# A change to a kernel

A Trainium2 kernel in Tile. Each change is traced through the code before it is run; then its result is given, and at the end why.

## The inputs

From the reference program:

~~~python
D_MODEL = 1024
BATCH = 1
SEQ = 2048
DEPTH = 1
GRID_W = 64
CTX_LEN = 256
FOURIER_WIDTH = D_MODEL // 4
FOURIER_GROUPS = 4
FOURIER_GROUP_DIM = FOURIER_WIDTH // FOURIER_GROUPS
RET_WIDTH = D_MODEL - FOURIER_WIDTH
RET_HEADS = 6
RET_V_DIM = RET_WIDTH // RET_HEADS
RET_QK_DIM = RET_V_DIM // 2
RET_QK_WIDTH = RET_HEADS * RET_QK_DIM
RET_CHUNK = 128
ROPE_BASE = 10000.0
D_FF = -(-8 * D_MODEL // (3 * 256)) * 256
PROJ_WIDTH = FOURIER_WIDTH + 2 * RET_QK_WIDTH + 2 * RET_WIDTH
LN_EPS = 1e-6
DEEPNORM_ALPHA = (2.0 * DEPTH) ** 0.25
DEEPNORM_BETA = (8.0 * DEPTH) ** -0.25
kernel_name = "hymba_fnet_retnet_deepnorm_dit"
F32 = jnp.float32
_first_inputs = setup_inputs
_narrow_inputs = setup_inputs
~~~

The reference program's inputs, by name, type and shape:

~~~text
x: float32 [1, 2048, 1024]
c: float32 [1, 1024]
ctx: float32 [1, 256, 1024]
c_ctx: float32 [1024]
w_mod: float32 [1, 1024, 6144]
b_mod: float32 [1, 6144]
w_in: float32 [1, 1024, 2560]
w_out: float32 [1, 1024, 1024]
decay_fwd: float32 [1, 6]
decay_bwd: float32 [1, 6]
ln1_g: float32 [1, 1024]
ln1_b: float32 [1, 1024]
w_ffn_gate: float32 [1, 1024, 2816]
w_ffn_up: float32 [1, 1024, 2816]
w_ffn_down: float32 [1, 2816, 1024]
ln2_g: float32 [1, 1024]
ln2_b: float32 [1, 1024]
~~~

## The kernel

This version passes the check below. Parts that the changes do not touch are left out, as marked.

~~~python
from contextlib import ExitStack
import numpy as np
import concourse.bass as bass
import concourse.tile as tile
from concourse import bass_utils, mybir
from concourse._compat import with_exitstack
F32 = mybir.dt.float32
F16 = mybir.dt.float16
AF = mybir.ActivationFunctionType
ALU = mybir.AluOpType
PSUM = bass.MemoryType.PSUM
P = 128
D = 1024
KT = D // P
SEQ = 2048
CTX = 256
NT = SEQ // P
NB = 4
BT = SEQ // NB
DFF = 2816
NJ = DFF // P
FW = 256
HEADS = 6
QKW = 384
RW = 768
PAIRS = 3
EPS = 1e-6
ALPHA = 2.0**0.25
SW = 256.0
SU = 16.0
SH = 16.0
SZ = 16.0
ISU = 1.0 / (SW * SU)
def _constants():
    tok = np.arange(SEQ)
# ... lines 36 to 68 left out
def layer_kernel(ctx: ExitStack, tc: tile.TileContext, a, out):
    nc = tc.nc
    V, S, G, T, Q = nc.vector, nc.scalar, nc.gpsimd, nc.tensor, nc.sync
# ... lines 72 to 76 left out
    w_out = a["w_out"][0]
    wg_in = a["w_ffn_gate"][0]
    wu_in = a["w_ffn_up"][0]
    wd_in = a["w_ffn_down"][0]
    outv = out[0]
# ... lines 82 to 85 left out
    def mk(pool, shape, dt=F32, tag=None, bufs=1):
        return pool.tile(shape, dt, name=nm(tag), tag=tag, bufs=bufs)
    dram = ctx.enter_context(tc.tile_pool(name="dram", bufs=1, space=bass.MemoryType.DRAM))
    def dram_tile(shape, dt, s):
        return dram.tile(shape, dt, name=nm(s), tag=nm(s), bufs=1)
    cp = ctx.enter_context(tc.tile_pool(name="const", bufs=1))
    def const(shape, tag, dt=F32):
        return cp.tile(shape, dt, name=tag, tag=tag, bufs=1)
    ident = const([P, P], "ident")
    Q.dma_start(ident, a["ident"])
    ones = const([P, 1], "ones")
    V.memset(ones, 1.0)
# ... lines 98 to 103 left out
    Q.dma_start(brow, b_mod.rearrange("o (k p) -> (o k) p", p=P))
    def split(hi, lo, raw, scale=SW):
        S.activation(hi, raw, AF.Copy, scale=scale)
        V.scalar_tensor_tensor(lo, raw, scale, hi, ALU.mult, ALU.subtract)
    def mm3(o, sh, sl, mh, ml, first, last):
        T.matmul(o, sh, mh, start=first, stop=False)
        T.matmul(o, sh, ml, start=False, stop=False)
        T.matmul(o, sl, mh, start=False, stop=last)
    def stats(pool, tiles, n, eps=EPS):
        mv = mk(pool, [P, n, 2], tag="mv", bufs=2)
        for i, xt in enumerate(tiles):
            st = mk(pool, [P, 2, 6], tag="st", bufs=2)
            for hf in range(2):
                V.bn_stats(st[:, hf], xt[:, hf * 512 : hf * 512 + 512])
            V.bn_aggr(mv[:, i], st.rearrange("p a b -> p (a b)"))
        ve = mk(pool, [P, n], tag="ve", bufs=2)
        V.tensor_scalar_add(ve, mv[:, :, 1], eps)
        rstd = mk(pool, [P, n], tag="rstd", bufs=2)
        G.tensor_tensor(rstd, ve, mhalf[:, 0:n], ALU.pow)
        nmr = mk(pool, [P, n], tag="nmr", bufs=2)
        V.scalar_tensor_tensor(nmr, mv[:, :, 0], -1.0, rstd, ALU.mult, ALU.mult)
        return rstd, nmr
    es_a = ExitStack()
    pa = es_a.enter_context(tc.tile_pool(name="pa", bufs=1, space=PSUM))
    ca = es_a.enter_context(tc.tile_pool(name="consta", bufs=1))
    up = es_a.enter_context(tc.tile_pool(name="u", bufs=1))
    wp = es_a.enter_context(tc.tile_pool(name="wa", bufs=1))
    es_f = ExitStack()
    ftp = es_f.enter_context(tc.tile_pool(name="ft", bufs=1))
    es_s = ExitStack()
    sp = es_s.enter_context(tc.tile_pool(name="start", bufs=1))
    pc = mk(pa, [P, 512], tag="misc", bufs=2)
# ... lines 136 to 141 left out
    for i in range(2):
        V.tensor_scalar(bmod[:, :, :, i], pb_[:, :, i], SU, SU * i, ALU.mult, ALU.add)
    def gemv(pool, raw, v, cols, tag):
        acc = mk(pool, [P, cols], tag=tag, bufs=2)
        V.tensor_scalar_mul(acc, raw[:, 0], sil[:, v, 0:1])
        for k in range(1, KT):
            V.scalar_tensor_tensor(acc, raw[:, k], sil[:, v, k : k + 1], acc, ALU.mult, ALU.add)
        return acc
# ... lines 150 to 153 left out
    uhi = [up.tile([P, KT, BT], F16, name=f"uhi{b}", tag=f"uhi{b}", bufs=1) for b in range(NB)]
    ulo = [up.tile([P, KT, BT], F16, name=f"ulo{b}", tag=f"ulo{b}", bufs=1) for b in range(NB)]
    chi = up.tile([P, KT, CTX], F16, name="chi", tag="chi", bufs=1)
    clo = up.tile([P, KT, CTX], F16, name="clo", tag="clo", bufs=1)
    def normalise(pool, xt):
        rstd, nmr = stats(pool, [xt], 1)
        S.activation(xt, xt, AF.Identity, scale=rstd, bias=nmr)
    def u_part(pool, xs, hi, lo, s, k, tag, on_act):
        w = len(xs) * P
        pt = mk(pa, [P, 512], tag=tag, bufs=1)
        for i, xt in enumerate(xs):
# ... lines 165 to 167 left out
        if on_act:
            S.activation(u32, pt[:, :w], AF.Identity, scale=s[:, 1:2], bias=s[:, 0:1])
        else:
            V.tensor_scalar(u32, pt[:, :w], s[:, 1:2], s[:, 0:1], ALU.mult, ALU.add)
        G.tensor_tensor(lo, u32, hi, ALU.subtract)
    def w_units(tiles, tag, segs, n):
        def unit(k2):
            raw = mk(wp, [P, 2, 512], tag="raw", bufs=2)
            at = 0
            for c0, w in segs:
                Q.dma_start(raw[:, :, at : at + w], w_in[k2 * 2 * P : (k2 + 1) * 2 * P, c0 : c0 + w].rearrange("(k p) n -> p k n", p=P))
                at += w
            for i in range(2):
                t = mk(wp, [P, 2, n], F16, tag=tag, bufs=KT)
                split(t[:, 0], t[:, 1], raw[:, i, :n])
                tiles.append(t)
        return [lambda k2=k2: unit(k2) for k2 in range(KT // 2)]
    def proj(ps, hi, lo, w, k, first=0, last=KT - 1, cols=slice(None)):
        mm3(ps, hi, lo, w[:, 0, cols], w[:, 1, cols], k == first, k == last)
    def load_x(b):
        r = []
        for i in range(4):
            t = mk(sp, [P, D], tag="x", bufs=9)
            Q.dma_start(t, x_in[(b * 4 + i) * P : (b * 4 + i + 1) * P])
            r.append(t)
        return r
    xs = {b: load_x(b) for b in range(2)}
    wf = []
    for unit in w_units(wf, "wgf", [(0, FW)], FW):
        unit()
    for b in range(2):
        for t in xs[b]:
            normalise(sp, t)
    fts = [mk(ftp, [P, 16, P], tag=f"fT{j}") for j in range(2)]
    F_TAGS = (("proj", 2), ("s0", 1), ("proj", 2), ("s1", 1))
# ... lines 203 to 211 left out
        raw = mk(sp, [P, KT, 2, P], tag="wm", bufs=3)
# ... lines 213 to 233 left out
    rope = ca.tile([P, NT, P], F32, name="rope", tag="rope", bufs=1)
# ... lines 235 to 278 left out
    dT = ca.tile([P, 6, P], F32, name="dT", tag="dT", bufs=1)
# ... lines 280 to 286 left out
    fp = es_f.enter_context(tc.tile_pool(name="four", bufs=1, reuse_waits="tile"))
# ... lines 288 to 291 left out
    c1, c2, c3 = (float(np.cos(np.pi * i / 8)) for i in (1, 2, 3))
    add, sub, mul = ALU.add, ALU.subtract, ALU.mult
    def fourier(j):
# ... lines 295 to 299 left out
        ee = mk(fp, [P, 4, P], tag="fee")
        eo = mk(fp, [P, 4, P], tag="feo")
        V.tensor_tensor(ee, e[:, 0:4], e[:, 4:8], add)
        V.tensor_tensor(eo, e[:, 0:4], e[:, 4:8], sub)
        R = mk(fp, [P, 9, P], tag="fR")
        J = mk(fp, [P, 9, P], tag="fJ")
# ... lines 306 to 314 left out
        V.scalar_tensor_tensor(R[:, 2], f3[:, 2], c2, eo[:, 0], mul, add)
        V.scalar_tensor_tensor(R[:, 6], f3[:, 2], -c2, eo[:, 0], mul, add)
        V.scalar_tensor_tensor(J[:, 2], f3[:, 3], c2, eo[:, 2], mul, add)
        V.scalar_tensor_tensor(J[:, 6], f3[:, 3], c2, eo[:, 2], mul, sub)
        d = mk(fp, [P, 3, P], tag="fd")
        s = mk(fp, [P, 3, P], tag="fs")
        V.tensor_tensor(d, o[:, 1:4], o[:, 7:4:-1], sub)
        V.tensor_tensor(s, o[:, 1:4], o[:, 7:4:-1], add)
        V.scalar_tensor_tensor(q[:, 0], d[:, 1], c2, o[:, 0], mul, add)
# ... lines 324 to 342 left out
        Y = mk(fp, [P, 16, 256], tag="fY")
# ... lines 344 to 368 left out
    for j in range(2):
# ... lines 370 to 374 left out
        fourier(j)
    es_f.close()
    es_r = ExitStack()
    rt = es_r.enter_context(tc.tile_pool(name="ret", bufs=1, reuse_waits="tile"))
    rp = es_r.enter_context(tc.tile_pool(name="ret1", bufs=1, reuse_waits="tile"))
    rz = es_r.enter_context(tc.tile_pool(name="ret2", bufs=1, reuse_waits="tile"))
    q0, k0 = FW, FW + QKW
    v0, g0 = FW + 2 * QKW, FW + 2 * QKW + RW
    gate_rows = [dram_tile([1, D], F32, f"gate{i}") for i in range(2)]
    def mod_sum(c0, v):
        raw = mk(wp, [P, KT, P], tag="raw", bufs=2)
        Q.dma_start(raw, w_mod[:, c0 : c0 + P].rearrange("(k p) n -> p k n", p=P))
        return gemv(rp, raw, v, P, "macc")
    def ctx_cols(k):
        accs = [mod_sum(i * D + k * P, 1) for i in range(2)]
        pm = mk(pa, [P, 2], tag="zt", bufs=1)
        for i in range(2):
            T.matmul(pm[:, i : i + 1], accs[i], ones, start=True, stop=True)
        mod_cols(smod[1][k], pm, 0, k)
# ... lines 394 to 401 left out
        c0 = (2 + 3 * gi) * D + c * P
# ... lines 403 to 415 left out
    def keys(p, kh, vt):
        kz = mk(rp, [P, 2, 2, 64], tag="kz", bufs=2)
        V.tensor_tensor(
            kz,
            kh.rearrange("p (h o d) -> p h o d", h=2, o=1).broadcast_to([P, 2, 2, 64]),
            ze[:, 2 * p : 2 * p + 2].rearrange("p h (f o) -> p h f o", o=1).broadcast_to([P, 2, 2, 64]),
            ALU.mult,
        )
        kv = mk(pa, [P, 512], tag="misc", bufs=2)
        for h in range(2):
            T.matmul(kv[:, h * P : (h + 1) * P], kz[:, h].rearrange("p f d -> p (f d)"), vt[:, h * P : (h + 1) * P], start=True, stop=True)
        return kv
    class Pair:
# ... lines 429 to 432 left out
            self.ctx_done, self.arrived, self.scanned = False, -1, 0
        def wq_units(self):
            p = self.p
            return w_units(self.wq, "wq", [(q0 + p * P, P), (k0 + p * P, P), (v0 + p * 256, 256)], 512)
        def wg_units(self):
            return w_units(self.wg, "wgf", [(g0 + self.p * 256, 256)], 256)
        def slot(self, j):
            if j not in self.slots:
                self.slots[j] = mk(rt, [P, 256], tag=f"kvs{j}", bufs=1)
            return self.slots[j]
        def context(self):
            p, kvc = self.p, []
            for t in range(2):
                ps = mk(pa, [P, 512], tag="proj", bufs=2)
                ts_ = slice(t * P, (t + 1) * P)
                for k in range(KT):
                    proj(ps[:, 128:512], chi[:, k, ts_], clo[:, k, ts_], self.wq[k], k, cols=slice(128, 512))
                kvt = mk(rp, [P, 384], tag="ckv", bufs=1)
                S.activation(kvt, ps[:, 128:512], AF.Copy, scale=ISU)
                kvc.append(keys(p, kvt[:, 0:P], kvt[:, P:384]))
                if t == 0:
                    c0 = mk(rp, [P, 256], tag="kvc", bufs=1)
                    S.copy(c0, kvc[0][:, 0:256])
            for h in range(2):
                hs = slice(h * P, (h + 1) * P)
                gc = gch[:, 2 * p + h : 2 * p + h + 1]
                V.scalar_tensor_tensor(self.slot(0)[0:64, hs], c0[0:64, hs], gc[0:64], kvc[1][0:64, hs], ALU.mult, ALU.add)
# ... lines 460 to 539 left out
        def gate(self, t, c):
            b, tt = divmod(t, 4)
            ts_ = slice(tt * P, (tt + 1) * P)
            ps = mk(pa, [P, 512], tag="proj", bufs=2)
            for k in range(KT):
                proj(ps[:, 0:256], uhi[b][:, k, ts_], ulo[b][:, k, ts_], self.wg[k], k)
            c["sg", t] = mk(rz, [P, 256], tag="sg", bufs=8)
            S.activation(c["sg", t], ps[:, 0:256], AF.Silu, scale=ISU)
        def cross(self, two, c):
            if "z" not in c:
                c["z"] = mk(rz, [P, 4, 2, P], tag="z4", bufs=1)
            pc_ = mk(pa, [P, 2, 2, P], tag="misc", bufs=2)
            y = mk(rz, [P, 2, 2, P], tag="y", bufs=2)
            for i, t in enumerate(two):
                for h in range(2):
                    T.matmul(pc_[:, i, h], self.qxT[t][:, h], self.slots[t][:, h * P : (h + 1) * P], start=True, stop=True)
                V.tensor_tensor(y[:, i].rearrange("p h e -> p (h e)"), pc_[:, i].rearrange("p h e -> p (h e)"), self.yin[t], ALU.add)
            sq = mk(rz, [P, 4, P], tag="sq", bufs=1)
            S.activation(sq, y.rearrange("p c h e -> p (c h) e"), AF.Square)
            ss = mk(rz, [P, 4], tag="ss", bufs=2)
            V.reduce_sum(ss, sq, axis=mybir.AxisListType.X)
            V.tensor_scalar(ss, ss, 1.0 / (P * SZ * SZ), EPS / (SZ * SZ), ALU.mult, ALU.add)
            rs = mk(rz, [P, 4], tag="rs", bufs=2)
            G.tensor_tensor(rs, ss, mhalf, ALU.pow)
            for i, t in enumerate(two):
                for h in range(2):
                    i4 = i * 2 + h
                    V.scalar_tensor_tensor(c["z"][:, t % 4, h], y[:, i, h], rs[:, i4 : i4 + 1], c["sg", t][:, h * P : (h + 1) * P], ALU.mult, ALU.mult)
        def emit_z(self, b, c):
            for h in range(2):
                pz = mk(pa, [P, 4, P], tag="zt", bufs=1)
                for i in range(4):
                    T.transpose(pz[:, i], c["z"][:, i, h], ident)
                zT = mk(rz, [P, 4, 2, P], F16, tag="zT", bufs=2)
                S.copy(zT[:, :, 0], pz)
                V.tensor_tensor(zT[:, :, 1], pz, zT[:, :, 0], ALU.subtract)
                Q.dma_start(zsp[b][:, 2 + 2 * self.p + h], zT)
        def first_pass(self, side):
            prev = None
            for s in range(NT + 1):
                t = self.order[s] if s < NT else None
                quanta = self.project(t) if s < NT else iter(())
                next(quanta, None)
                next(quanta, None)
                if prev:
                    self.turn(*prev)
                next(quanta, None)
                if prev:
                    self.score(*prev)
                next(quanta, None)
                if s < NT:
                    c = {}
                    self.rotate(t, c)
                if prev:
                    self.inner(*prev)
                    self.arrived += 1
                    self.scans(2)
                prev = (t, c) if s < NT else None
                side(s)
            self.scans(NT)
        def second_pass(self, order, side):
            d = 0 if order[0] == 0 else 1
            prev = None
            for n in range(NB + 1):
                blk = order[n * 4 : n * 4 + 4]
                c = {}
                for i in range(4):
                    if blk:
                        self.gate(blk[i], c)
                    if i < 2:
                        for t in blk[2 * i : 2 * i + 2]:
                            self.scan1(d, t)
                        if prev:
                            self.cross(prev[0][2 * i : 2 * i + 2], prev[1])
                    side(n * 4 + i)
                if prev:
                    self.emit_z(prev[0][0] // 4, prev[1])
                prev = (blk, c)
    asc = list(range(NT))
    dsc = asc[::-1]
    orders = [(asc, dsc), (dsc, asc), (dsc, asc)]
    pairs = [Pair(p, orders[p][0]) for p in range(PAIRS)]
    rest = [lambda i=i, c=c: gate_row(i, c) for i in range(2) for c in range(KT)] + [lambda k=k: mod2_cols(k) for k in range(KT)]
    for unit in pairs[0].wq_units():
        unit()
    for p, pair in enumerate(pairs):
        wgu = pair.wg_units()
# ... lines 627 to 641 left out
        def side2(s):
            if s >= 2 and s % 2 == 0 and nxt:
                nxt.pop(0)()
            elif rest:
                rest.pop(0)()
        pair.first_pass(side1)
        while wgu:
            wgu.pop(0)()
        pair.second_pass(orders[p][1], side2)
    while rest:
        rest.pop(0)()
    es_r.close()
    es_a.close()
    A11, A12, S2, S3, A22, S1, S4 = range(7)
    def left(q, s):
        G.tensor_tensor(s[0], q[2], q[3], ALU.add)
        G.tensor_tensor(s[2], q[0], q[2], ALU.subtract)
        G.tensor_tensor(s[1], s[0], q[0], ALU.subtract)
        G.tensor_tensor(s[3], q[1], s[1], ALU.subtract)
        return [q[0], q[1], s[1], s[2], q[3], s[0], s[3]]
    def right(pool, q):
        t = [mk(pool, [P, 512], tag="wt", bufs=4) for _ in range(4)]
        G.tensor_tensor(t[0], q[1], q[0], ALU.subtract)
        G.tensor_tensor(t[1], q[3], t[0], ALU.subtract)
        G.tensor_tensor(t[2], q[3], q[1], ALU.subtract)
        G.tensor_tensor(t[3], q[2], t[1], ALU.subtract)
        ops = []
        for src in (q[0], q[2], t[1], t[2], t[3], t[0], q[3]):
            w = mk(pool, [P, 2, 512], F16, tag="ws", bufs=10)
            split(w[:, 0], w[:, 1], src)
            ops.append(w)
        return ops
    u2_d = dram_tile([P, 7, 4, 4, 2, P], F16, "u2")
    x1_d = [dram_tile([P, D], F32, "x1") for _ in range(NT)]
    es_c = ExitStack()
    ua = es_c.enter_context(tc.tile_pool(name="u2a", bufs=1, reuse_waits="tile"))
    u2 = [None, None]
    u2[1] = [ua.tile([P, 4, 4, 2, P], F16, name=f"u2a{o}", tag=f"u2a{o}", bufs=1) for o in range(7)]
    es_b = ExitStack()
    pb = es_b.enter_context(tc.tile_pool(name="pb", bufs=1, space=PSUM, reuse_waits="tile"))
    bl = es_b.enter_context(tc.tile_pool(name="bl", bufs=1, reuse_waits="tile"))
    bw = es_b.enter_context(tc.tile_pool(name="bw", bufs=1, reuse_waits="tile"))
    bx = es_b.enter_context(tc.tile_pool(name="bx", bufs=1, reuse_waits="tile"))
    bz = es_b.enter_context(tc.tile_pool(name="bz", bufs=1, reuse_waits="tile"))
    bs = es_b.enter_context(tc.tile_pool(name="bs", bufs=1, reuse_waits="tile"))
    bp = es_b.enter_context(tc.tile_pool(name="b", bufs=1, reuse_waits="tile"))
    def rows(pool, src, tag):
        t = mk(pool, [P, D], tag=tag)
        Q.dma_start(t, src.partition_broadcast(P))
        return t
    gt1 = rows(bp, gate_rows[0][0:1, :], "gt")
    wo = []
    for k in range(KT):
        raw = mk(bp, [P, D], tag="raw", bufs=2)
        Q.dma_start(raw, w_out[k * P : (k + 1) * P])
        V.tensor_tensor(raw, raw, gt1, ALU.mult)
        t = mk(bw, [P, 2, D], F16, tag="wo", bufs=KT)
        split(t[:, 0], t[:, 1], raw)
        wo.append(t)
    g1 = rows(bp, a["ln1_g"], "row0")
    b1 = rows(bp, a["ln1_b"], "row1")
    RS = SW * SZ
    def out_proj(t, between=None):
        b, i = divmod(t, 4)
        zt = mk(bz, [P, KT, 2, P], F16, tag="zt", bufs=4)
        Q.dma_start(zt, zsp[b][:, :, i])
        xr = mk(bx, [P, D], tag="xr", bufs=2)
        Q.dma_start(xr, x_in[t * P : (t + 1) * P])
        r = mk(bl, [P, D], tag="r", bufs=3)
        for hf in range(2):
            fs = slice(hf * 512, hf * 512 + 512)
            po = mk(pb, [P, 512], tag="po", bufs=4)
            for k in range(KT):
                mm3(po, zt[:, k, 0], zt[:, k, 1], wo[k][:, 0, fs], wo[k][:, 1, fs], k == 0, k == KT - 1)
            V.scalar_tensor_tensor(r[:, fs], xr[:, fs], ALPHA * RS, po, ALU.mult, ALU.add)
        if between:
            between()
        with tc.high_priority():
            rstd, nmr = stats(bl, [r], 1, EPS * RS * RS)
            S.activation(r, r, AF.Identity, scale=rstd, bias=nmr)
            V.tensor_tensor(r, r, g1, ALU.mult)
            V.tensor_tensor(r, r, b1, ALU.add)
            S.dma_start(x1_d[t], r)
            rstd, nmr = stats(bl, [r], 1)
            h = mk(bl, [P, D], tag="xh", bufs=4)
            S.activation(h, r, AF.Identity, scale=rstd, bias=nmr)
        return h
    def u2_part(sb, i, xh):
        q = mk(bl, [P, 4, 4, P], tag="q", bufs=1)
        for k in range(4):
            pt = mk(pb, [P, 2, 2, P], tag="tr", bufs=4)
            for c in range(2):
                for half in range(2):
                    kk = c * 4 + k
                    T.transpose(pt[:, c, half], xh[half][:, kk * P : (kk + 1) * P], ident)
            for c in range(2):
                s = smod2[c * 4 + k]
                dst = q.rearrange("p (f c) k t -> p c k f t", c=2)[:, c, k]
                if c:
                    S.activation(dst, pt[:, c], AF.Identity, scale=s[:, 1:2], bias=s[:, 0:1])
                else:
                    V.tensor_scalar(dst, pt[:, c], s[:, 1:2], s[:, 0:1], ALU.mult, ALU.add)
        sums = mk(bl, [P, 4, 4, P], tag="sums", bufs=1)
        ops = left([q[:, o] for o in range(4)], [sums[:, o] for o in range(4)])
        us = None if sb else mk(bs, [P, 7, 4, 2, P], F16, tag="us", bufs=1)
        for o, src in enumerate(ops):
            dst = u2[1][o][:, i] if sb else us[:, o]
            S.copy(dst[:, :, 0], src)
            (V if o in (2, 5) else G).tensor_tensor(dst[:, :, 1], src, dst[:, :, 0], ALU.subtract)
        if not sb:
            S.dma_start(u2_d[:, :, i], us)
    late = None
    for sb in (0, 1):
        for i in range(4):
            xh = [out_proj(sb * 8 + i)]
            xh.append(out_proj(sb * 8 + 4 + i, late))
            late = lambda a=(sb, i, xh): u2_part(*a)
    late()
    es_b.close()
    pcp = es_c.enter_context(tc.tile_pool(name="pc", bufs=1, space=PSUM, reuse_waits="tile"))
    cq = es_c.enter_context(tc.tile_pool(name="post", bufs=1, reuse_waits="tile"))
    ub = es_c.enter_context(tc.tile_pool(name="u2b", bufs=1, reuse_waits="tile"))
    cw = es_c.enter_context(tc.tile_pool(name="cw", bufs=1, reuse_waits="tile"))
    u2[0] = [None] * 7
    for o in range(6, -1, -1):
        u2[0][o] = ub.tile([P, 4, 4, 2, P], F16, name=f"u2b{o}", tag=f"u2b{o}", bufs=1)
    def weights(src, j):
        quads = []
        for c in range(4):
            raw = mk(cw, [P, 512], tag="raw", bufs=6)
            r0, c0 = (c // 2) * 512, (j + HJ * (c % 2)) * P
            Q.dma_start(raw.rearrange("p (k n) -> p k n", k=4), src[r0 : r0 + 512, c0 : c0 + P].rearrange("(k p) n -> p k n", p=P))
            quads.append(raw)
        return [t.rearrange("p s (k n) -> p s k n", k=4) for t in right(cw, quads)]
    HJ = NJ // 2
    h_d = [[dram_tile([P, HJ, 2, 512], F16, "h") for _ in range(7)] for _ in range(2)]
    wd_d = [dram_tile([P, HJ, 2, 512], F16, "wd") for _ in range(7)]
    w0 = weights(wg_in, 0)
    for o in range(7):
        Q.dma_start(u2[0][o], u2_d[:, o])
    gt2 = rows(cw, gate_rows[1][0:1, :], "gt")
    HS = SH * ISU
    for j in range(HJ):
        sg = [mk(cq, [P, 4, 512], tag="sg", bufs=2) for _ in range(2)]
        for gu, src in enumerate((wg_in, wu_in)):
            w = w0 if j == 0 and gu == 0 else weights(src, j)
            st = [{}, {}]
            def post(o, sb, ps):
                d = st[sb]
                def done(quad, src):
                    dst = sg[sb][:, quad]
                    if gu == 0:
                        V.tensor_tensor(dst, src, ps, ALU.add)
                        S.activation(dst, dst, AF.Silu, scale=ISU)
                    else:
                        c = mk(cq, [P, 512], tag="c", bufs=2)
                        V.tensor_tensor(c, src, ps, ALU.add)
                        V.scalar_tensor_tensor(dst, c, HS, dst, ALU.mult, ALU.mult)
                if o == 0:
                    d["p"] = mk(cq, [P, 512], tag="p", bufs=2)
                    S.copy(d["p"], ps)
                elif o == 1:
                    done(0, d["p"])
# ... lines 805 to 815 left out
                else:
                    done(1, d["a"])
            def prod(o, sb):
                ps = mk(pcp, [P, 512], tag="gu", bufs=8)
                pv = ps.rearrange("p (i t) -> p i t", i=4)
                for k in range(4):
                    mm3(pv, w[o][:, 0, k], w[o][:, 1, k], u2[sb][o][:, :, k, 0], u2[sb][o][:, :, k, 1], k == 0, k == 3)
                post(o, sb, ps)
# ... lines 824 to 827 left out
            else:
                for o in range(7):
                    for sb in range(2):
                        prod(o, sb)
        for sb in range(2):
            s = mk(cq, [P, 4, 512], tag="hs", bufs=1)
            ops = left([sg[sb][:, o] for o in range(4)], [s[:, o] for o in range(4)])
            for o, src in enumerate(ops):
                ht = mk(cq, [P, 2, 512], F16, tag="ht", bufs=4)
                S.copy(ht[:, 0], src)
                V.tensor_tensor(ht[:, 1], src, ht[:, 0], ALU.subtract)
                Q.dma_start(h_d[sb][o][:, j], ht)
        quads = []
        for c in range(4):
            raw = mk(cw, [P, 512], tag="raw", bufs=6)
            r0, c0 = (j + HJ * (c // 2)) * P, (c % 2) * 512
            Q.dma_start(raw, wd_in[r0 : r0 + P, c0 : c0 + 512])
            G.tensor_tensor(raw, raw, gt2[:, c0 : c0 + 512], ALU.mult)
            quads.append(raw)
        for o, t in enumerate(right(cw, quads)):
            Q.dma_start(wd_d[o][:, j], t)
    es_c.close()
    es_d = ExitStack()
    pd_ = es_d.enter_context(tc.tile_pool(name="pd", bufs=1, space=PSUM, reuse_waits="tile"))
    dq = es_d.enter_context(tc.tile_pool(name="d", bufs=1, reuse_waits="tile"))
    g2 = rows(dq, a["ln2_g"], "row0")
    b2 = rows(dq, a["ln2_b"], "row1")
    RS = SW * SH
    cuts = ((0, 4), (4, 8), (8, 11))
    def finish(t, c0, c1):
        x1 = mk(dq, [P, D], tag="x1", bufs=2)
        Q.dma_start(x1, x1_d[t])
        for hf, c in enumerate((c0, c1)):
            fs = slice(hf * 512, hf * 512 + 512)
            V.scalar_tensor_tensor(x1[:, fs], x1[:, fs], ALPHA * RS, c, ALU.mult, ALU.add)
        rstd, nmr = stats(dq, [x1], 1, EPS * RS * RS)
        S.activation(x1, x1, AF.Identity, scale=rstd, bias=nmr)
        V.tensor_tensor(x1, x1, g2, ALU.mult)
        V.tensor_tensor(x1, x1, b2, ALU.add)
        Q.dma_start(outv[t * P : (t + 1) * P], x1)
    st = [{} for _ in range(8)]
    for o in range(7):
        wt, ht = {}, {}
        for lo, hi in cuts:
            t = mk(dq, [P, hi - lo, 2, 512], F16, tag="wd", bufs=5)
            Q.dma_start(t, wd_d[o][:, lo:hi])
            for j in range(lo, hi):
                wt[j] = t[:, j - lo]
        for it in range(8):
            sb, i = divmod(it, 4)
            if i == 0:
                for lo, hi in cuts:
                    t = mk(dq, [P, hi - lo, 2, 512], F16, tag="h", bufs=8)
                    Q.dma_start(t, h_d[sb][o][:, lo:hi])
                    for j in range(lo, hi):
                        ht[j] = t[:, j - lo]
            ts_ = slice(i * P, (i + 1) * P)
            ps = mk(pd_, [P, 512], tag="pd", bufs=8)
            for j in range(HJ):
                mm3(ps, ht[j][:, 0, ts_], ht[j][:, 1, ts_], wt[j][:, 0], wt[j][:, 1], j == 0, j == HJ - 1)
            d = st[it]
            lo_t = sb * 8 + i
            if o < 4:
                nme = "pcab"[o]
                d[nme] = mk(dq, [P, 512], tag=nme, bufs=8)
                if o == 0:
                    S.copy(d[nme], ps)
                else:
                    V.tensor_tensor(d[nme], d["a" if o == 3 else "p"], ps, ALU.add)
            elif o == 4:
                V.tensor_tensor(d["p"], d["b"], ps, ALU.add)
            elif o == 5:
                V.tensor_tensor(d["b"], d["b"], ps, ALU.add)
                V.tensor_tensor(d["a"], d["a"], ps, ALU.add)
                finish(lo_t + 4, d["p"], d["b"])
            else:
                V.tensor_tensor(d["a"], d["a"], ps, ALU.add)
                finish(lo_t, d["c"], d["a"])
    es_d.close()
_INS = [
    "x", "c", "ctx", "c_ctx", "w_mod", "b_mod", "w_in", "w_out", "decay_fwd", "decay_bwd",
    "ln1_g", "ln1_b", "w_ffn_gate", "w_ffn_up", "w_ffn_down", "ln2_g", "ln2_b",
]
_OUTS = [((1, SEQ, D), "float32")]
def kernel(**inputs):
# ... lines 913 to 917 left out
    for name, v in given.items():
        arrays[f"in_{name}_dram"] = v
        args[name] = nc.dram_tensor(f"in_{name}_dram", v.shape, mybir.dt.from_np(v.dtype), kind="ExternalInput").ap()
    shape, dtype = _OUTS[0]
    out = nc.dram_tensor("out_0_dram", shape, mybir.dt.from_np(np.dtype(dtype)), kind="ExternalOutput").ap()
# ... lines 923 to 927 left out
~~~

## The check

Each version is built for the chip and then run in the instruction-level simulator with its race detector on. The run must end, and the outputs must be finite and agree with the reference within bounds. A version can fail by a data race, a semaphore race, a deadlock, NaN or inf, wrong values, a read of memory that it has not written, or a refusal by the build. The simulator fills memory that was never written with NaN and refuses most reads of bytes that still belong to an earlier tile. Tile gives a tile its slot at its first write; tiles of one tag take their slots in the order in which the code first writes them, while other ready work may be reordered; a deadlock over slots is found when the kernel is built. The race detector takes semaphore waits and drains, with what follows from them, as order. Queue order serves between TensorE's matmuls and transposes, except in the row-tile case below; on another engine it does not order a compute instruction's write after an earlier compute instruction's read, whatever the distance. It also counts as data races, when nothing orders them, two engines on one PSUM bank and 32-partition quadrant, reads included; two matmuls from different row tiles of one tiling mode into one bank and quadrant; and two Pool instructions in which different Q7 cores both read or both write the same 16 partitions, the cores being counted from each operand's start partition. A wait on an engine's compute instruction covers its earlier compute instructions. Most reads of SBUF or PSUM bytes last written under another tensor's name are refused, padding included.

## Change 1, to the kernel above

~~~diff
--- before.py
+++ after.py
@@ -91,6 +91,11 @@
     cp = ctx.enter_context(tc.tile_pool(name="const", bufs=1))
     def const(shape, tag, dt=F32):
         return cp.tile(shape, dt, name=tag, tag=tag, bufs=1)
+    wp = ctx.enter_context(tc.tile_pool(name="w", bufs=1))
+    def raw_tile(shape=(P, 2, 512), dt=F32):
+        return mk(wp, list(shape), dt, tag="raw", bufs=3)
+    def ws_tile(shape=(P, 2, 512), dt=F16):
+        return mk(wp, list(shape), dt, tag="ws", bufs=12)
     ident = const([P, P], "ident")
     Q.dma_start(ident, a["ident"])
     ones = const([P, 1], "ones")
@@ -109,12 +114,10 @@
         T.matmul(o, sh, mh, start=first, stop=False)
         T.matmul(o, sh, ml, start=False, stop=False)
         T.matmul(o, sl, mh, start=False, stop=last)
-    def stats(pool, tiles, n, eps=EPS):
+    def rstd_of(pool, sts, eps):
+        n = len(sts)
         mv = mk(pool, [P, n, 2], tag="mv", bufs=2)
-        for i, xt in enumerate(tiles):
-            st = mk(pool, [P, 2, 6], tag="st", bufs=2)
-            for hf in range(2):
-                V.bn_stats(st[:, hf], xt[:, hf * 512 : hf * 512 + 512])
+        for i, st in enumerate(sts):
             V.bn_aggr(mv[:, i], st.rearrange("p a b -> p (a b)"))
         ve = mk(pool, [P, n], tag="ve", bufs=2)
         V.tensor_scalar_add(ve, mv[:, :, 1], eps)
@@ -123,11 +126,18 @@
         nmr = mk(pool, [P, n], tag="nmr", bufs=2)
         V.scalar_tensor_tensor(nmr, mv[:, :, 0], -1.0, rstd, ALU.mult, ALU.mult)
         return rstd, nmr
+    def stats(pool, tiles, n, eps=EPS):
+        sts = []
+        for xt in tiles:
+            st = mk(pool, [P, 2, 6], tag="st", bufs=2)
+            for hf in range(2):
+                V.bn_stats(st[:, hf], xt[:, hf * 512 : hf * 512 + 512])
+            sts.append(st)
+        return rstd_of(pool, sts, eps)
     es_a = ExitStack()
     pa = es_a.enter_context(tc.tile_pool(name="pa", bufs=1, space=PSUM))
     ca = es_a.enter_context(tc.tile_pool(name="consta", bufs=1))
     up = es_a.enter_context(tc.tile_pool(name="u", bufs=1))
-    wp = es_a.enter_context(tc.tile_pool(name="wa", bufs=1))
     es_f = ExitStack()
     ftp = es_f.enter_context(tc.tile_pool(name="ft", bufs=1))
     es_s = ExitStack()
@@ -170,17 +180,22 @@
         else:
             V.tensor_scalar(u32, pt[:, :w], s[:, 1:2], s[:, 0:1], ALU.mult, ALU.add)
         G.tensor_tensor(lo, u32, hi, ALU.subtract)
-    def w_units(tiles, tag, segs, n):
+    def w_units(tiles, segs, n):
         def unit(k2):
-            raw = mk(wp, [P, 2, 512], tag="raw", bufs=2)
+            raw = raw_tile()
             at = 0
             for c0, w in segs:
                 Q.dma_start(raw[:, :, at : at + w], w_in[k2 * 2 * P : (k2 + 1) * 2 * P, c0 : c0 + w].rearrange("(k p) n -> p k n", p=P))
                 at += w
-            for i in range(2):
-                t = mk(wp, [P, 2, n], F16, tag=tag, bufs=KT)
-                split(t[:, 0], t[:, 1], raw[:, i, :n])
-                tiles.append(t)
+            if n == 512:
+                for i in range(2):
+                    t = ws_tile()
+                    split(t[:, 0], t[:, 1], raw[:, i])
+                    tiles.append(t)
+            else:
+                t = ws_tile((P, 2, 2, n))
+                split(t[:, :, 0], t[:, :, 1], raw[:, :, :n])
+                tiles.extend((t[:, 0], t[:, 1]))
         return [lambda k2=k2: unit(k2) for k2 in range(KT // 2)]
     def proj(ps, hi, lo, w, k, first=0, last=KT - 1, cols=slice(None)):
         mm3(ps, hi, lo, w[:, 0, cols], w[:, 1, cols], k == first, k == last)
@@ -193,7 +208,7 @@
         return r
     xs = {b: load_x(b) for b in range(2)}
     wf = []
-    for unit in w_units(wf, "wgf", [(0, FW)], FW):
+    for unit in w_units(wf, [(0, FW)], FW):
         unit()
     for b in range(2):
         for t in xs[b]:
@@ -316,8 +331,7 @@
         V.scalar_tensor_tensor(R[:, 6], f3[:, 2], -c2, eo[:, 0], mul, add)
         V.scalar_tensor_tensor(J[:, 2], f3[:, 3], c2, eo[:, 2], mul, add)
         V.scalar_tensor_tensor(J[:, 6], f3[:, 3], c2, eo[:, 2], mul, sub)
-        d = mk(fp, [P, 3, P], tag="fd")
-        s = mk(fp, [P, 3, P], tag="fs")
+        d, s = ee[:, 0:3], eo[:, 0:3]
         V.tensor_tensor(d, o[:, 1:4], o[:, 7:4:-1], sub)
         V.tensor_tensor(s, o[:, 1:4], o[:, 7:4:-1], add)
         V.scalar_tensor_tensor(q[:, 0], d[:, 1], c2, o[:, 0], mul, add)
@@ -375,14 +389,14 @@
         fourier(j)
     es_f.close()
     es_r = ExitStack()
-    rt = es_r.enter_context(tc.tile_pool(name="ret", bufs=1, reuse_waits="tile"))
-    rp = es_r.enter_context(tc.tile_pool(name="ret1", bufs=1, reuse_waits="tile"))
-    rz = es_r.enter_context(tc.tile_pool(name="ret2", bufs=1, reuse_waits="tile"))
+    rt = es_r.enter_context(tc.tile_pool(name="ret", bufs=1, side="right", reuse_waits="tile"))
+    rp = es_r.enter_context(tc.tile_pool(name="ret1", bufs=1, side="right", reuse_waits="tile"))
+    rz = es_r.enter_context(tc.tile_pool(name="ret2", bufs=1, side="right", reuse_waits="tile"))
     q0, k0 = FW, FW + QKW
     v0, g0 = FW + 2 * QKW, FW + 2 * QKW + RW
     gate_rows = [dram_tile([1, D], F32, f"gate{i}") for i in range(2)]
     def mod_sum(c0, v):
-        raw = mk(wp, [P, KT, P], tag="raw", bufs=2)
+        raw = raw_tile((P, KT, P))
         Q.dma_start(raw, w_mod[:, c0 : c0 + P].rearrange("(k p) n -> p k n", p=P))
         return gemv(rp, raw, v, P, "macc")
     def ctx_cols(k):
@@ -433,9 +447,9 @@
             self.ctx_done, self.arrived, self.scanned = False, -1, 0
         def wq_units(self):
             p = self.p
-            return w_units(self.wq, "wq", [(q0 + p * P, P), (k0 + p * P, P), (v0 + p * 256, 256)], 512)
+            return w_units(self.wq, [(q0 + p * P, P), (k0 + p * P, P), (v0 + p * 256, 256)], 512)
         def wg_units(self):
-            return w_units(self.wg, "wgf", [(g0 + self.p * 256, 256)], 256)
+            return w_units(self.wg, [(g0 + self.p * 256, 256)], 256)
         def slot(self, j):
             if j not in self.slots:
                 self.slots[j] = mk(rt, [P, 256], tag=f"kvs{j}", bufs=1)
@@ -447,11 +461,11 @@
                 ts_ = slice(t * P, (t + 1) * P)
                 for k in range(KT):
                     proj(ps[:, 128:512], chi[:, k, ts_], clo[:, k, ts_], self.wq[k], k, cols=slice(128, 512))
-                kvt = mk(rp, [P, 384], tag="ckv", bufs=1)
+                kvt = mk(rz, [P, 384], tag="sq", bufs=1)
                 S.activation(kvt, ps[:, 128:512], AF.Copy, scale=ISU)
                 kvc.append(keys(p, kvt[:, 0:P], kvt[:, P:384]))
                 if t == 0:
-                    c0 = mk(rp, [P, 256], tag="kvc", bufs=1)
+                    c0 = mk(rz, [P, 256], tag="y", bufs=2)
                     S.copy(c0, kvc[0][:, 0:256])
             for h in range(2):
                 hs = slice(h * P, (h + 1) * P)
@@ -543,7 +557,7 @@
             ps = mk(pa, [P, 512], tag="proj", bufs=2)
             for k in range(KT):
                 proj(ps[:, 0:256], uhi[b][:, k, ts_], ulo[b][:, k, ts_], self.wg[k], k)
-            c["sg", t] = mk(rz, [P, 256], tag="sg", bufs=8)
+            c["sg", t] = mk(rz, [P, 256], tag="sg", bufs=7)
             S.activation(c["sg", t], ps[:, 0:256], AF.Silu, scale=ISU)
         def cross(self, two, c):
             if "z" not in c:
@@ -615,6 +629,20 @@
                 if prev:
                     self.emit_z(prev[0][0] // 4, prev[1])
                 prev = (blk, c)
+    wo = [[], []]
+    gt1 = []
+    def wo_unit(hf, k2, make):
+        if not gt1:
+            t = raw_tile((P, D))
+            Q.dma_start(t, gate_rows[0][0:1, :].partition_broadcast(P))
+            gt1.append(t)
+        raw = raw_tile()
+        Q.dma_start(raw, w_out[k2 * 2 * P : (k2 + 1) * 2 * P, hf * 512 : hf * 512 + 512].rearrange("(k p) n -> p k n", p=P))
+        for i in range(2):
+            V.tensor_tensor(raw[:, i], raw[:, i], gt1[0][:, hf * 512 : hf * 512 + 512], ALU.mult)
+            t = make()
+            split(t[:, 0], t[:, 1], raw[:, i])
+            wo[hf].append(t)
     asc = list(range(NT))
     dsc = asc[::-1]
     orders = [(asc, dsc), (dsc, asc), (dsc, asc)]
@@ -644,12 +672,10 @@
                 nxt.pop(0)()
             elif rest:
                 rest.pop(0)()
+            elif p == PAIRS - 1 and s >= 3 and s % 2 and s < 11:
+                wo_unit(0, s // 2 - 1, ws_tile)
         pair.first_pass(side1)
-        while wgu:
-            wgu.pop(0)()
         pair.second_pass(orders[p][1], side2)
-    while rest:
-        rest.pop(0)()
     es_r.close()
     es_a.close()
     A11, A12, S2, S3, A22, S1, S4 = range(7)
@@ -659,17 +685,22 @@
         G.tensor_tensor(s[1], s[0], q[0], ALU.subtract)
         G.tensor_tensor(s[3], q[1], s[1], ALU.subtract)
         return [q[0], q[1], s[1], s[2], q[3], s[0], s[3]]
-    def right(pool, q):
-        t = [mk(pool, [P, 512], tag="wt", bufs=4) for _ in range(4)]
-        G.tensor_tensor(t[0], q[1], q[0], ALU.subtract)
-        G.tensor_tensor(t[1], q[3], t[0], ALU.subtract)
-        G.tensor_tensor(t[2], q[3], q[1], ALU.subtract)
-        G.tensor_tensor(t[3], q[2], t[1], ALU.subtract)
+    def right(qa, qb):
+        q0, q1, q2, q3 = qa[:, 0], qa[:, 1], qb[:, 0], qb[:, 1]
         ops = []
-        for src in (q[0], q[2], t[1], t[2], t[3], t[0], q[3]):
-            w = mk(pool, [P, 2, 512], F16, tag="ws", bufs=10)
+        def op(src):
+            w = ws_tile()
             split(w[:, 0], w[:, 1], src)
             ops.append(w)
+        t1 = ws_tile((P, 512), F32)
+        op(q0)
+        op(q2)
+        G.tensor_tensor(q0, q1, q0, ALU.subtract)
+        G.tensor_tensor(t1, q3, q0, ALU.subtract)
+        G.tensor_tensor(q1, q3, q1, ALU.subtract)
+        G.tensor_tensor(q2, q2, t1, ALU.subtract)
+        for src in (t1, q1, q2, q0, q3):
+            op(src)
         return ops
     u2_d = dram_tile([P, 7, 4, 4, 2, P], F16, "u2")
     x1_d = [dram_tile([P, D], F32, "x1") for _ in range(NT)]
@@ -679,25 +710,17 @@
     u2[1] = [ua.tile([P, 4, 4, 2, P], F16, name=f"u2a{o}", tag=f"u2a{o}", bufs=1) for o in range(7)]
     es_b = ExitStack()
     pb = es_b.enter_context(tc.tile_pool(name="pb", bufs=1, space=PSUM, reuse_waits="tile"))
-    bl = es_b.enter_context(tc.tile_pool(name="bl", bufs=1, reuse_waits="tile"))
-    bw = es_b.enter_context(tc.tile_pool(name="bw", bufs=1, reuse_waits="tile"))
-    bx = es_b.enter_context(tc.tile_pool(name="bx", bufs=1, reuse_waits="tile"))
-    bz = es_b.enter_context(tc.tile_pool(name="bz", bufs=1, reuse_waits="tile"))
-    bs = es_b.enter_context(tc.tile_pool(name="bs", bufs=1, reuse_waits="tile"))
-    bp = es_b.enter_context(tc.tile_pool(name="b", bufs=1, reuse_waits="tile"))
+    def right_pool(es, name):
+        return es.enter_context(tc.tile_pool(name=name, bufs=1, side="right", reuse_waits="tile"))
+    bl, bp, bw, bx, bz = [right_pool(es_b, n) for n in ("bl", "b", "bw", "bx", "bz")]
+    es_u = ExitStack()
+    bs = es_u.enter_context(tc.tile_pool(name="bs", bufs=1, reuse_waits="tile"))
     def rows(pool, src, tag):
         t = mk(pool, [P, D], tag=tag)
         Q.dma_start(t, src.partition_broadcast(P))
         return t
-    gt1 = rows(bp, gate_rows[0][0:1, :], "gt")
-    wo = []
-    for k in range(KT):
-        raw = mk(bp, [P, D], tag="raw", bufs=2)
-        Q.dma_start(raw, w_out[k * P : (k + 1) * P])
-        V.tensor_tensor(raw, raw, gt1, ALU.mult)
-        t = mk(bw, [P, 2, D], F16, tag="wo", bufs=KT)
-        split(t[:, 0], t[:, 1], raw)
-        wo.append(t)
+    for k2 in range(KT // 2):
+        wo_unit(1, k2, lambda: mk(bw, [P, 2, 512], F16, tag="wo", bufs=KT))
     g1 = rows(bp, a["ln1_g"], "row0")
     b1 = rows(bp, a["ln1_b"], "row1")
     RS = SW * SZ
@@ -712,7 +735,7 @@
             fs = slice(hf * 512, hf * 512 + 512)
             po = mk(pb, [P, 512], tag="po", bufs=4)
             for k in range(KT):
-                mm3(po, zt[:, k, 0], zt[:, k, 1], wo[k][:, 0, fs], wo[k][:, 1, fs], k == 0, k == KT - 1)
+                mm3(po, zt[:, k, 0], zt[:, k, 1], wo[hf][k][:, 0], wo[hf][k][:, 1], k == 0, k == KT - 1)
             V.scalar_tensor_tensor(r[:, fs], xr[:, fs], ALPHA * RS, po, ALU.mult, ALU.add)
         if between:
             between()
@@ -750,39 +773,68 @@
             (V if o in (2, 5) else G).tensor_tensor(dst[:, :, 1], src, dst[:, :, 0], ALU.subtract)
         if not sb:
             S.dma_start(u2_d[:, :, i], us)
+    u2[0] = [None] * 7
+    def u2_early(o):
+        u2[0][o] = ue.tile([P, 4, 4, 2, P], F16, name=f"u2b{o}", tag=f"u2b{o}", bufs=1)
+        Q.dma_start(u2[0][o], u2_d[:, o])
     late = None
     for sb in (0, 1):
         for i in range(4):
+            if sb and i == 1:
+                es_u.close()
+                ue = es_c.enter_context(tc.tile_pool(name="u2e", bufs=1, reuse_waits="tile"))
+                u2_early(0)
+                u2_early(1)
             xh = [out_proj(sb * 8 + i)]
             xh.append(out_proj(sb * 8 + 4 + i, late))
             late = lambda a=(sb, i, xh): u2_part(*a)
     late()
     es_b.close()
     pcp = es_c.enter_context(tc.tile_pool(name="pc", bufs=1, space=PSUM, reuse_waits="tile"))
+    ue = es_c.enter_context(tc.tile_pool(name="u2b", bufs=1, reuse_waits="tile"))
     cq = es_c.enter_context(tc.tile_pool(name="post", bufs=1, reuse_waits="tile"))
-    ub = es_c.enter_context(tc.tile_pool(name="u2b", bufs=1, reuse_waits="tile"))
-    cw = es_c.enter_context(tc.tile_pool(name="cw", bufs=1, reuse_waits="tile"))
-    u2[0] = [None] * 7
-    for o in range(6, -1, -1):
-        u2[0][o] = ub.tile([P, 4, 4, 2, P], F16, name=f"u2b{o}", tag=f"u2b{o}", bufs=1)
     def weights(src, j):
-        quads = []
-        for c in range(4):
-            raw = mk(cw, [P, 512], tag="raw", bufs=6)
-            r0, c0 = (c // 2) * 512, (j + HJ * (c % 2)) * P
-            Q.dma_start(raw.rearrange("p (k n) -> p k n", k=4), src[r0 : r0 + 512, c0 : c0 + P].rearrange("(k p) n -> p k n", p=P))
-            quads.append(raw)
-        return [t.rearrange("p s (k n) -> p s k n", k=4) for t in right(cw, quads)]
+        raws = []
+        for c in range(2):
+            raw = raw_tile((P, 2, 4, P))
+            Q.dma_start(raw, src[c * 512 : c * 512 + 512].rearrange("(k p) (c n) -> p c k n", p=P, c=2)[:, :, :, j * P : (j + 1) * P])
+            raws.append(raw.rearrange("p c k n -> p c (k n)"))
+        return [t.rearrange("p s (k n) -> p s k n", k=4) for t in right(*raws)]
     HJ = NJ // 2
     h_d = [[dram_tile([P, HJ, 2, 512], F16, "h") for _ in range(7)] for _ in range(2)]
     wd_d = [dram_tile([P, HJ, 2, 512], F16, "wd") for _ in range(7)]
     w0 = weights(wg_in, 0)
-    for o in range(7):
-        Q.dma_start(u2[0][o], u2_d[:, o])
-    gt2 = rows(cw, gate_rows[1][0:1, :], "gt")
+    for o in range(2, 7):
+        u2_early(o)
+    gt2 = rows(cq, gate_rows[1][0:1, :], "gt")
     HS = SH * ISU
     for j in range(HJ):
         sg = [mk(cq, [P, 4, 512], tag="sg", bufs=2) for _ in range(2)]
+        sums = {}
+        def h_out(sb, o, src):
+            ht = mk(cq, [P, 2, 512], F16, tag="ht", bufs=4)
+            S.copy(ht[:, 0], src)
+            V.tensor_tensor(ht[:, 1], src, ht[:, 0], ALU.subtract)
+            Q.dma_start(h_d[sb][o][:, j], ht)
+        def h_part(sb, quad):
+            h = [sg[sb][:, o] for o in range(4)]
+            if quad == 0:
+                h_out(sb, A11, h[0])
+            elif quad == 3:
+                sums[sb] = mk(cq, [P, 4, 512], tag="hs", bufs=1)
+                s1, s2, s3 = (sums[sb][:, o] for o in range(3))
+                h_out(sb, A22, h[3])
+                G.tensor_tensor(s1, h[2], h[3], ALU.add)
+                G.tensor_tensor(s3, h[0], h[2], ALU.subtract)
+                G.tensor_tensor(s2, s1, h[0], ALU.subtract)
+                h_out(sb, S3, s3)
+                h_out(sb, S1, s1)
+                h_out(sb, S2, s2)
+            elif quad == 1:
+                s4 = sums[sb][:, 3]
+                G.tensor_tensor(s4, h[1], sums[sb][:, 1], ALU.subtract)
+                h_out(sb, A12, h[1])
+                h_out(sb, S4, s4)
         for gu, src in enumerate((wg_in, wu_in)):
             w = w0 if j == 0 and gu == 0 else weights(src, j)
             st = [{}, {}]
@@ -797,6 +849,7 @@
                         c = mk(cq, [P, 512], tag="c", bufs=2)
                         V.tensor_tensor(c, src, ps, ALU.add)
                         V.scalar_tensor_tensor(dst, c, HS, dst, ALU.mult, ALU.mult)
+                        h_part(sb, quad)
                 if o == 0:
                     d["p"] = mk(cq, [P, 512], tag="p", bufs=2)
                     S.copy(d["p"], ps)
@@ -829,80 +882,104 @@
                 for o in range(7):
                     for sb in range(2):
                         prod(o, sb)
-        for sb in range(2):
-            s = mk(cq, [P, 4, 512], tag="hs", bufs=1)
-            ops = left([sg[sb][:, o] for o in range(4)], [s[:, o] for o in range(4)])
-            for o, src in enumerate(ops):
-                ht = mk(cq, [P, 2, 512], F16, tag="ht", bufs=4)
-                S.copy(ht[:, 0], src)
-                V.tensor_tensor(ht[:, 1], src, ht[:, 0], ALU.subtract)
-                Q.dma_start(h_d[sb][o][:, j], ht)
-        quads = []
-        for c in range(4):
-            raw = mk(cw, [P, 512], tag="raw", bufs=6)
-            r0, c0 = (j + HJ * (c // 2)) * P, (c % 2) * 512
-            Q.dma_start(raw, wd_in[r0 : r0 + P, c0 : c0 + 512])
-            G.tensor_tensor(raw, raw, gt2[:, c0 : c0 + 512], ALU.mult)
-            quads.append(raw)
-        for o, t in enumerate(right(cw, quads)):
+        raws = []
+        for c in range(2):
+            raw = raw_tile()
+            Q.dma_start(raw.rearrange("p c n -> p (c n)"), wd_in[(j + HJ * c) * P : (j + HJ * c + 1) * P])
+            G.tensor_tensor(raw.rearrange("p c n -> p (c n)"), raw.rearrange("p c n -> p (c n)"), gt2, ALU.mult)
+            raws.append(raw)
+        for o, t in enumerate(right(*raws)):
             Q.dma_start(wd_d[o][:, j], t)
     es_c.close()
     es_d = ExitStack()
     pd_ = es_d.enter_context(tc.tile_pool(name="pd", bufs=1, space=PSUM, reuse_waits="tile"))
     dq = es_d.enter_context(tc.tile_pool(name="d", bufs=1, reuse_waits="tile"))
-    g2 = rows(dq, a["ln2_g"], "row0")
-    b2 = rows(dq, a["ln2_b"], "row1")
     RS = SW * SH
-    cuts = ((0, 4), (4, 8), (8, 11))
-    def finish(t, c0, c1):
-        x1 = mk(dq, [P, D], tag="x1", bufs=2)
-        Q.dma_start(x1, x1_d[t])
-        for hf, c in enumerate((c0, c1)):
-            fs = slice(hf * 512, hf * 512 + 512)
-            V.scalar_tensor_tensor(x1[:, fs], x1[:, fs], ALPHA * RS, c, ALU.mult, ALU.add)
-        rstd, nmr = stats(dq, [x1], 1, EPS * RS * RS)
-        S.activation(x1, x1, AF.Identity, scale=rstd, bias=nmr)
-        V.tensor_tensor(x1, x1, g2, ALU.mult)
-        V.tensor_tensor(x1, x1, b2, ALU.add)
-        Q.dma_start(outv[t * P : (t + 1) * P], x1)
-    st = [{} for _ in range(8)]
+    cuts = [(lo, min(lo + 2, HJ)) for lo in range(0, HJ, 2)]
+    def wd_load(o):
+        r = []
+        for j in range(HJ):
+            t = mk(dq, [P, 2, 512], F16, tag="wd", bufs=HJ) if o % 2 else ws_tile()
+            Q.dma_start(t, wd_d[o][:, j])
+            r.append(t)
+        return r
+    def h_load(o, sb):
+        r = []
+        for lo, hi in cuts:
+            if o == 0 and sb == 0 and hi <= 6:
+                t = raw_tile((P, 2, 2, 512), F16)
+            else:
+                t = mk(dq, [P, 2, 2, 512], F16, tag="h", bufs=12)
+            Q.dma_start(t[:, : hi - lo], h_d[sb][o][:, lo:hi])
+            r.extend(t[:, j - lo] for j in range(lo, hi))
+        return r
+    tok = [(it // 4) * 8 + it % 4 for it in range(8)]
+    res = {}
+    def res_load(t):
+        res[t] = mk(dq, [P, D], tag="res", bufs=16)
+        Q.dma_start(res[t], x1_d[t])
+    half = [slice(0, 512), slice(512, 1024)]
+    st6 = {}
+    def residual(t, hf, c):
+        V.scalar_tensor_tensor(res[t][:, half[hf]], res[t][:, half[hf]], ALPHA * RS, c, ALU.mult, ALU.add)
+    def moments(t, hf):
+        if t not in st6:
+            st6[t] = mk(dq, [P, 2, 6], tag="st6", bufs=16)
+        V.bn_stats(st6[t][:, hf], res[t][:, half[hf]])
+    def finish(t):
+        rstd, nmr = rstd_of(dq, [st6[t]], EPS * RS * RS)
+        for hf in half:
+            r = res[t][:, hf]
+            S.activation(r, r, AF.Identity, scale=rstd, bias=nmr)
+            V.tensor_tensor(r, r, g2[:, hf], ALU.mult)
+            V.tensor_tensor(r, r, b2[:, hf], ALU.add)
+            Q.dma_start(outv[t * P : (t + 1) * P, hf], r)
+    pt = [None] * 8
     for o in range(7):
-        wt, ht = {}, {}
-        for lo, hi in cuts:
-            t = mk(dq, [P, hi - lo, 2, 512], F16, tag="wd", bufs=5)
-            Q.dma_start(t, wd_d[o][:, lo:hi])
-            for j in range(lo, hi):
-                wt[j] = t[:, j - lo]
+        w = wd_load(o)
         for it in range(8):
             sb, i = divmod(it, 4)
             if i == 0:
-                for lo, hi in cuts:
-                    t = mk(dq, [P, hi - lo, 2, 512], F16, tag="h", bufs=8)
-                    Q.dma_start(t, h_d[sb][o][:, lo:hi])
-                    for j in range(lo, hi):
-                        ht[j] = t[:, j - lo]
+                h = h_load(o, sb)
+                if o == 0 and sb == 0:
+                    g2 = rows(dq, a["ln2_g"], "row0")
+                    b2 = rows(dq, a["ln2_b"], "row1")
+            t = tok[it]
+            if o < 2:
+                res_load(t + 4 * (o == 0))
             ts_ = slice(i * P, (i + 1) * P)
             ps = mk(pd_, [P, 512], tag="pd", bufs=8)
             for j in range(HJ):
-                mm3(ps, ht[j][:, 0, ts_], ht[j][:, 1, ts_], wt[j][:, 0], wt[j][:, 1], j == 0, j == HJ - 1)
-            d = st[it]
-            lo_t = sb * 8 + i
-            if o < 4:
-                nme = "pcab"[o]
-                d[nme] = mk(dq, [P, 512], tag=nme, bufs=8)
-                if o == 0:
-                    S.copy(d[nme], ps)
-                else:
-                    V.tensor_tensor(d[nme], d["a" if o == 3 else "p"], ps, ALU.add)
+                mm3(ps, h[j][:, 0, ts_], h[j][:, 1, ts_], w[j][:, 0], w[j][:, 1], j == 0, j == HJ - 1)
+            if o == 0:
+                pt[it] = mk(dq, [P, 512], tag="p", bufs=8)
+                S.copy(pt[it], ps)
+            elif o == 1:
+                c = mk(dq, [P, 512], tag="c", bufs=2)
+                V.tensor_tensor(c, pt[it], ps, ALU.add)
+                residual(t, 0, c)
+                moments(t, 0)
+            elif o == 2:
+                V.tensor_tensor(pt[it], pt[it], ps, ALU.add)
+            elif o == 3:
+                c = mk(dq, [P, 512], tag="c", bufs=2)
+                V.tensor_tensor(c, pt[it], ps, ALU.add)
+                residual(t, 1, pt[it])
+                residual(t + 4, 0, c)
+                residual(t + 4, 1, c)
             elif o == 4:
-                V.tensor_tensor(d["p"], d["b"], ps, ALU.add)
-            elif o == 5:
-                V.tensor_tensor(d["b"], d["b"], ps, ALU.add)
-                V.tensor_tensor(d["a"], d["a"], ps, ALU.add)
-                finish(lo_t + 4, d["p"], d["b"])
+                r = res[t + 4][:, half[0]]
+                V.tensor_tensor(r, r, ps, ALU.add)
+                moments(t + 4, 0)
             else:
-                V.tensor_tensor(d["a"], d["a"], ps, ALU.add)
-                finish(lo_t, d["c"], d["a"])
+                t4 = t + 4 if o == 5 else t
+                r = res[t4][:, half[1]]
+                V.tensor_tensor(r, r, ps, ALU.add)
+                moments(t4, 1)
+                if o == 5:
+                    r = res[t][:, half[1]]
+                    V.tensor_tensor(r, r, ps, ALU.add)
+                finish(t4)
     es_d.close()
 _INS = [
     "x", "c", "ctx", "c_ctx", "w_mod", "b_mod", "w_in", "w_out", "decay_fwd", "decay_bwd",
~~~

### Trace

1. Hunks in order.
- `wp` moves to `ctx`. `raw_tile` has tag "raw", 3 slots of 4096 B. `ws_tile` has tag "ws", 12 slots of 2048 B.
- `stats` is split into `stats` and `rstd_of`.
- `w_units` uses both tags and packs the 256-wide pieces two per tile.
- `fourier`: `d, s` become views of `ee`, `eo`.
- The `ret*` pools go to the right side. `kvt` takes tag "sq", `c0` takes tag "y", "sg" drops from 8 to 7.
- `wo_unit` and the list `gt1` are new, and the trailing drains of `wgu` and `rest` go away.
- `right` works in place on the raws.
- Phase B: right-side pools, `es_u`, and `u2_early` loading u2 parts 0 and 1.
- Phase C: new `weights`, and `h_out`/`h_part` inside `done`, using tags "ht" (4) and "hs" (1).
- Phase D: `res`, `st6`, new "wd" and "h" loads.

2. Does "ws" run out in the attention phase? `wf` takes 4 tiles and pair 0's `wq` takes 8, which is 12. `wg` (4) follows `wf`, the next `wq` (8) follows the old `wq`, and `wo_unit(0, ...)` makes 8 after the last `wq`. The peak is 12, so it fits. For the packed form, `t[:, 0]` is [P, 2, 256] with hi at index 0, as `w[:, 0, cols]` expects.

3. Is `rest` emptied without the drain? It holds 16 + 8 = 24 items. `side2` runs 20 times per pair. If `nxt` holds the four `wq` units, at least 16 calls reach `rest` in each of pairs 0 and 1, which covers 24. In pair 2, s = 3, 5, 7, 9 give `s // 2 - 1` = 0, 1, 2, 3. The filling of `nxt` and the pops of `wgu` in `side1` are left out.

4. "sg" with 7 slots: a block entering adds one gate to four held (5), `cross` frees two (3), then 4, then 2, then up to 4. The peak is 5. "sq" needs 2048 B and `kvt` uses 1536 B of it. Both close.

5. The `fourier` views: the printed reads `eo[:, 0]` and `eo[:, 2]` come before `d` and `s` are written. Later reads of `ee` are left out, so nothing is claimed there.

6. `right` in place: `q0 = q1 - q0` is the old t0, `t1 = q3 - q0` the old t1, `q1 = q3 - q1` the old t2, `q2 = q2 - t1` the old t3. The order `t1, q1, q2, q0, q3` after `q0, q2` matches the old tuple. `op(q0)` and `op(q2)` read before the overwrites, and Tile tracks that dependency. In `weights`, column (c n) with n = 1408 gives `(j + HJ*c)*P`, as before.

7. Raw slots with `gt1` held: one is pinned and two remain, each `wo_unit` needs one. No cycle. The last reader is `wo_unit(1, 3, ...)`.

8. Pool order in phase B: `late` for (0, 3) runs inside sb = 1, i = 0, and `es_u.close()` comes at i = 1. All four slices of `u2_d` are then written in the code, so `u2_early(0)` has its data. On the left, `bs` is above `ua` and is closed before `u2e` opens.

9. Space. Phase B: ua 57344, w 36864, u2e 16384, bl 45056, rows 8192, wo 16384, xr 8192, zt 16384, which is 204800 B plus small tiles and constants. Phase C: u2 parts 114688, w 36864, printed post tags 45056, so 196608; with two assumed hidden two-slot tags, 204800. The old phase C formed the same way was 208896 with the same constants, and it fitted. The new totals are smaller, and no refusal follows.

10. Phase C, `h_part`. Old code ran `for sb in range(2)` after all products, so one "hs" tile was finished before the next began. New code writes `sums[sb] = mk(cq, [P, 4, 512], tag="hs", bufs=1)` at quad 3 and reads it again at quad 1 (`s4`). Does a second "hs" tile come between? The printed branch is `for o in range(7): for sb in range(2): prod(o, sb)`. The last branch of `post` is `done(1, d["a"])`, so quad 1 comes at o = 6. Quad 3 is done in a branch before it (the exact o is left out; phase D's matching accumulation suggests 5). Taking o = 5, with gu = 1:
- prod(5, 0): `sums[0]` is written and takes the only slot.
- prod(5, 1): `sums[1]` is to be written first, and it needs that slot.
- prod(6, 0): `G.tensor_tensor(s4, h[1], sums[0][:, 1])` and `h_out(0, S4, s4)` are the last accesses of `sums[0]`.
If quad 3 were at another earlier o, the same order would hold.

11. Can the scheduler rescue this by running the Pool subtraction for `s4` of sb = 0 early? That operation does not depend on `sums[1]`, so it may be reordered. The release of `sums[0]` also needs `S.copy(ht[:, 0], src)` in `h_out(0, S4, s4)`, which reads `s4`. That copy is the first write of an "ht" tile. Tiles of tag "ht" get their first writes in code order, and ahead of it stand the ones from prod(5, 1): A22, then `h_out(1, S3, s3)`, S1 and S2. The copy for S3 of sb = 1 reads `s3` in `sums[1]`, which has no slot.

12. The circle: `sums[1]` waits for the release of `sums[0]`; the release waits for the "ht" copy of S4 with sb = 0; that copy comes after the "ht" copy of S3 with sb = 1; that copy waits for `sums[1]`. The four slots of "ht" do not help, because the order of first writes binds and not the count. Only an sb-outer order would avoid it. The omitted branch before the `else` is a special case whose condition is unseen; the `else` handles the ordinary trips, and one gu = 1 trip there suffices.

13. Remaining values. S1, S2, S3 at indices 0, 1, 2 and `s4 = h[1] - S2` match `left`. Phase D: at o = 3 half 1 of t takes a, both halves of t+4 take b, then M4, M5 and M6 are added, as in the old code. "res" has 16 tiles in 16 slots. The "wd" loads alternate between 11 slots and "ws". The first h load takes 3 raw and 3 "h" slots. These close.

14. The four-dimensional DRAM pattern in `weights` is within a 4-D tensor layout, but the Trainium skill does not say whether the builder accepts it for a DMA, so it stays a minor doubt. The slot circle around "hs" is independent of timing and is met when the kernel is built. The forecast is a deadlock over slots, found by the build.

Verdict before the run: it deadlocks (chance of passing: 5 in 100).

### Result

The version deadlocked.

~~~text
DeadlockException: Deadlock detected!
Tile hs_2100_10279 (needed by I-10285, InstTensorTensor from kernel.py::828) is waiting for a slot of tag 'hs' of pool 'post' (bufs=1); all of that tag's slots are held by hs_2093_10242.
Tile sg_2123_10388 (needed by I-10463, InstTensorTensor from kernel.py::846) is waiting for a slot of tag 'sg' of pool 'post' (bufs=2); all of that tag's slots are held by sg_2037_9819, sg_2038_9820.
Tile raw_2252_11233 (needed by I-11234, InstDMACopy from kernel.py::800) is waiting for a slot of tag 'raw' of pool 'w' (bufs=3); all of that tag's slots are held by raw_2221_10989, raw_2222_10991, raw_2251_11231.
Tile gu_2165_10662 (needed by I-10663, InstMatmult from kernel.py::114) is waiting for a slot of tag 'gu' of pool 'pc' (bufs=8); all of that tag's slots are held by gu_2139_10450, gu_2140_10465, gu_2149_10540, gu_2150_10555, gu_2151_10570, gu_2152_10586, gu_2153_10602, gu_2154_10617.
Tile ws_2229_11013 (needed by I-11014, InstActivation from kernel.py::111) is waiting for a slot of tag 'ws' of pool 'w' (bufs=12); all of that tag's slots are held by ws_2158_10637, ws_2159_10640, ws_2160_10647, ws_2161_10650, ws_2162_10653, ws_2163_10656, ws_2164_10659, ws_2224_10994, ws_2225_10997, ws_2226_11004, ws_2227_11007, ws_2228_11010.
If the tiles on a line above must be live at the same time, raise bufs= for their tag or give some of them another tag.
  line 1000, in kernel: with tile.TileContext(nc) as tc:
~~~

## Trying a fix

Steps 10 to 12 found it: `hs_2100_10279` is `sums[1]`, its holder `hs_2093_10242` is `sums[0]`, with `bufs=1`. The other lines follow from it. The sums need room without that slot; a second one adds 8192 B to step 9's tight total, so spent `sg` quadrants serve.

~~~diff
--- before.py
+++ after.py
@@ -811,5 +811,4 @@
     for j in range(HJ):
         sg = [mk(cq, [P, 4, 512], tag="sg", bufs=2) for _ in range(2)]
-        sums = {}
         def h_out(sb, o, src):
             ht = mk(cq, [P, 2, 512], F16, tag="ht", bufs=4)
@@ -822,6 +821,5 @@
                 h_out(sb, A11, h[0])
             elif quad == 3:
-                sums[sb] = mk(cq, [P, 4, 512], tag="hs", bufs=1)
-                s1, s2, s3 = (sums[sb][:, o] for o in range(3))
+                s1, s2, s3 = h[3], h[0], h[2]
                 h_out(sb, A22, h[3])
                 G.tensor_tensor(s1, h[2], h[3], ALU.add)
@@ -832,6 +830,6 @@
                 h_out(sb, S2, s2)
             elif quad == 1:
-                s4 = sums[sb][:, 3]
-                G.tensor_tensor(s4, h[1], sums[sb][:, 1], ALU.subtract)
+                s4 = h[2]
+                G.tensor_tensor(s4, h[1], h[0], ALU.subtract)
                 h_out(sb, A12, h[1])
                 h_out(sb, S4, s4)
~~~

Without tag "hs" the circle has no slot to wait for. Each quadrant is overwritten after its last reader in code order: S1 over `h[3]`, S3 over `h[2]`, S2 over `h[0]`, then S4 over S3. The post pool shrinks by 8192 B. `sg` now lives until the S4 split, which waits for nothing of the next trip. Quad 2 likely precedes quad 3, as the change already required. Hidden `fourier` reads or later phases may still fail. Chance of passing: 77 in 100.

The patched version passed the check.

The passing run shows that no circle over slots is left once tag "hs" is gone; the patched version was not run on a chip. The patch cures the fault for the check and keeps the early `h_part`. It adds order: S1 now waits for the split of A22 out of `h[3]`, S2 for that of A11 out of `h[0]`, and S4 for that of S3 out of `h[2]`. That quad 2 precedes quad 3 was a guess at left-out lines, marked likely; the passing run settles it, since the sums at quad 3 read `h[2]` and would otherwise have wrong values.

## Why change 1 failed

The deciding rule is the check's own: tiles of one tag are first written in code order, so neither free "ht" slots nor the independence of the subtraction lets the last reader of the first sums move ahead. No "ht" line is printed; that link of the circle follows from the rule and the order of the code. Before the change, each "hs" tile was finished inside one trip of `for sb in range(2)`.

On a chip. The build stops while the instructions are being ordered, so no program exists and nothing reaches a chip.

The trace in hindsight. The forecast was right. Step 10 decided it, with steps 11 and 12 closing the escape by reordering. Step 12 is false in "Only an sb-outer order would avoid it": the patched version keeps the o-outer order and has no "hs" tile. Quad 3 at o = 5 was taken from left-out lines; any branch between `done(0, d["p"])` and the last one gives the same order. Steps 3 and 5 also rest on left-out lines. The byte sums of step 9, recounted, hold at 204800, 196608 and 208896. The patched version, which differs in the lines of the sums alone, settles for the check the four-dimensional DRAM pattern of step 14, the views of step 5 and the draining of `rest`. Space is settled in phase C for a total 8192 B below step 9's.

To carry over. When work on the tiles of a tag is moved from after a loop into its trips, list first write and last use per tile in the new interleaved order. If a tile that needs an earlier tile's slot has its first write before that earlier tile's last use, check whether that use must wait, through data, a slot or a tag's first-write order, for work that needs the later tile.
